# A change to a kernel

A Trainium2 kernel in Tile for eight cores. Each change is traced through the code before it is run; then its result is given, and at the end why.

## The inputs

From the reference program:

~~~python
D_MODEL = 1024
BATCH = 1
SEQ = 1024
DEPTH = 1
RET_HEADS = 4
RET_DK = 128
RET_DV = 256
RET_CHUNK = 128
SWA_HEADS = 8
SWA_KV_HEADS = 2
SWA_DH = 64
WINDOW = 128
D_FF = 4 * D_MODEL
EPS = 1e-6
RET_QK = RET_HEADS * RET_DK
RET_V = RET_HEADS * RET_DV
SWA_Q = SWA_HEADS * SWA_DH
SWA_KV = SWA_KV_HEADS * SWA_DH
IN_SPLITS = (RET_QK, RET_QK, RET_V, RET_V, SWA_Q, SWA_KV, SWA_KV, D_MODEL, D_MODEL)
D_IN = sum(IN_SPLITS)
SPLIT_IDX = tuple(int(i) for i in np.cumsum(IN_SPLITS)[:-1])
MIX_WIDTH = D_MODEL
POOL_WIDTH = MIX_WIDTH // 2
POOL_WINDOWS = (2, 4, 8, 16)
N_POOL_GROUPS = len(POOL_WINDOWS)
POOL_GROUP_WIDTH = POOL_WIDTH // N_POOL_GROUPS
ATTN_WIDTH = MIX_WIDTH - POOL_WIDTH
HEAD_DIM = 64
N_HEADS = ATTN_WIDTH // HEAD_DIM
IN_WIDTH = POOL_WIDTH + 3 * ATTN_WIDTH + N_HEADS
D_FF_2 = 4 * D_MODEL
BLOCK_Q = 128
LN_EPS = 1e-5
NEG_INF = -1e30
ALPHA = float((2.0 * DEPTH) ** 0.25)
BETA = float((8.0 * DEPTH) ** -0.25)
_drawn_inputs = setup_float32
def setup_float32(seed=0):
    out = dict(first_inputs(seed))
    for name, value in second_inputs(seed + 1).items():
        if name != "x":
            out[name + "_2"] = value
    return out
def setup_float32(seed=0):
    import zlib
    import numpy as np
    out = dict(_drawn_inputs(seed))
    spreads = {}
    factors = {'post_mix_norm': 3.557,
     'pre_mlp_norm': 4.133,
     'post_mlp_norm': 4.521,
     'b_f_2': 4.328,
     'pool_scale_2': 3.191,
     'ln2_b_2': 2.667}
    for name, (base, spread) in spreads.items():
        noise = np.random.default_rng([zlib.crc32(name.encode()), seed]).standard_normal(out[name].shape)
        drawn = base * np.exp(spread * noise) if base else spread * noise
        out[name] = __import__('jax').numpy.asarray(drawn.astype(out[name].dtype))
    for name, factor in factors.items():
        out[name] = (out[name] * factor).astype(out[name].dtype)
    return out
def setup_inputs():
    return {k: jnp.asarray(v).astype(jnp.bfloat16) for k, v in setup_float32(0).items()}
~~~

## The kernel

This version passes the check below. Lines that stand in the diff are not repeated here, as marked.

~~~python
import numpy as np
import ml_dtypes
from concourse import mybir
import concourse.bass as bass
BF = mybir.dt.bfloat16
F32 = mybir.dt.float32
AF = mybir.ActivationFunctionType
ALU = mybir.AluOpType
AX = mybir.AxisListType
G8 = [list(range(8))]
EPS = 1e-6
LN_EPS = 1e-5
ALPHA = float(2.0 ** 0.25)
NEG = -1e30
WINS = (2, 4, 8, 16)
def input_shard_spec():
    ax = ("core_a", "core_b", "hbm")
    return {
        "x": (None, ax, None),
        "w_up": (None, None, ax),
        "w_down": (None, ax, None),
        "w_mlp1_2": (None, None, ax),
        "w_mlp2_2": (None, ax, None),
        "sinks": (None, ax),
    }
def _tables():
    bf = ml_dtypes.bfloat16
    i = np.arange(128)
    ident = np.eye(128, dtype=np.float32)
    mqk = np.where(i[None, :] > i[:, None], NEG, 0.0).astype(np.float32)
    mkq = np.ascontiguousarray(mqk.T)
    common = np.concatenate([ident, mqk, mkq], axis=1).astype(bf)
    tri = (i[:, None] <= i[None, :]).astype(np.float32)
    ones = np.ones((128, 128), np.float32)
    fcommon = np.concatenate([tri, ones], axis=1)
    percore_f = np.zeros((8, 128, 131), np.float32)
    percore_b = np.zeros((8, 128, 512 + 1024), np.float32)
    k = np.arange(256)
    dist = i[:, None] + 128 - k[None, :]
    valid = (dist >= 0) & (dist < 128)
    for c in range(8):
        h = c // 2
        lg = np.log(1.0 - 2.0 ** (-5.0 - h))
        dmat = np.where(i[None, :] >= i[:, None], np.exp(-lg * (i[:, None] + 1.0)) * 128 ** -0.5, 0.0)
        percore_f[c, :, :128] = dmat
        percore_f[c, :, 128] = np.exp(lg * (127.0 - i)) * 128 ** -0.5
        percore_f[c, :, 129] = np.exp(lg * (i + 1.0))
        percore_f[c, :, 130] = np.exp(lg * 128.0)
        slope = 2.0 ** (-(c + 1.0))
        tab = np.where(valid, -slope * dist, NEG)
        percore_b[c, :, 0:256] = tab
        tab0 = tab.copy()
        tab0[:, :128] = NEG
        percore_b[c, :, 256:512] = tab0
        for g, w in enumerate(WINS):
            cnt = np.minimum(128.0 * c + i + 1.0, float(w))
            band = ((i[:, None] <= i[None, :]) & (i[:, None] > i[None, :] - w)) / cnt[None, :]
            band = band - ident
            percore_b[c, :, 512 + g * 128:512 + (g + 1) * 128] = band
            if c > 0:
                j = np.arange(16) - 16
                hb = (j[:, None] > i[None, :] - w) / cnt[None, :]
                percore_b[c, (c - 1) * 16:c * 16, 1024 + g * 128:1024 + (g + 1) * 128] = hb
    return common, fcommon, percore_f, percore_b.astype(bf)
def kernel(tc, ins, outs):
    nc = tc.nc
    out = outs[0]
    common, fcommon, percore_f, percore_b = _tables()
    t_common = nc.inline_tensor(common, name="t_common")
    t_fcommon = nc.inline_tensor(fcommon, name="t_fcommon")
    t_pf = nc.inline_tensor(percore_f.reshape(8 * 128, 131), name="t_pf")
    t_pb = nc.inline_tensor(percore_b.reshape(8 * 128, 1536), name="t_pb")
    V, S, P, T = nc.vector, nc.scalar, nc.gpsimd, nc.tensor
    sp = nc.sync
    with tc.sbuf_pool(name="sb", bufs=1) as sb, tc.psum_pool(name="pa", bufs=3) as pa, tc.psum_pool(name="pb", bufs=2) as pb:
        def psA(name, shape=(128, 1024), dt=F32):
            return pa.tile(list(shape), dt, tag="A", name=name)
        def psB(name, shape=(128, 512), dt=F32):
# ... lines 79 to 85 stand in the diff
        V.memset(eps5[:], LN_EPS)
        eps64 = st("eps64", [128, 1], F32)
        V.memset(eps64[:], 4.0 * EPS)
        x0 = st("x0", [128, 1024])
        sp.dma_start(out=x0[:], in_=ins["x"][0])
# ... lines 91 to 151 stand in the diff
        def allgather(name, mine, tag):
            ev = [st(f"{name}{j}", [128, 8] + list(m.shape[1:]), tag=f"{tag}{j}") for j, m in enumerate(mine)]
            with tc.collective(replica_groups=G8, shared_outs=[e[:] for e in ev], sems=len(ev)) as cc:
                for j, (e, m) in enumerate(zip(ev, mine)):
                    n = cc.remote_dma_broadcast_einops(e[:], m[:], remote_sem=cc.sems[j], repeat="R p k t -> S p R k t")
                    cc.wait_inc(cc.sems[j], n, acquire=[e[:]])
            return ev
        def alltoall(name, srcs, dsts):
            with tc.collective(replica_groups=G8, shared_outs=[d[:] for d in dsts], sems=len(dsts)) as cc:
# ... lines 161 to 194 stand in the diff
                for h in range(2):
                    T.matmul(prj[b][:, h * 512:(h + 1) * 512], wq[:, k, b * 128:(b + 1) * 128], xk(k)[:, h * 4:(h + 1) * 4, :], start=(k == 0), stop=(k == 7))
        qT = st("qT", [128, 1024])
        kT = st("kT", [128, 1024])
        qsT = st("qsT", [64, 1024])
        ksT = st("ksT", [64, 1024])
        S.copy(out=qT[:], in_=prj[0][:])
        V.tensor_copy(out=kT[:], in_=prj[1][:])
        S.activation(out=qsT[:], in_=prj[2][0:64, :], func=AF.Copy, scale=0.125)
        V.tensor_copy(out=ksT[:], in_=prj[2][64:128, :])
        vt = st("vt", [128, 8, 128])
        vst = st("vst", [128, 8, 65])
        P.memset(vst[:, :, 64:65], 1.0)
        for r2 in range(4):
            p = psB(f"pv{r2}", (128, 2, 256))
            for rr in range(2):
                for k in range(8):
                    T.matmul(p[:, rr, 0:192], xk(k)[:, 2 * r2 + rr, :], wv[:, k, :], start=(k == 0), stop=(k == 7))
            V.tensor_copy(out=vt[:, 2 * r2:2 * r2 + 2, :], in_=p[:, :, 0:128])
            S.copy(out=vst[:, 2 * r2:2 * r2 + 2, 0:64], in_=p[:, :, 128:192])
        ptile = st("ptile", [128, 8, 128])
        for n4 in range(2):
            p = psB(f"rs{n4}", (128, 4, 128))
            for n in range(4):
                c0 = (n4 * 4 + n) * 128
                T.matmul(p[:, n, :], kT[:, c0:c0 + 128], qT[:, c0:c0 + 128], start=True, stop=True)
            V.tensor_tensor(out=ptile[:, n4 * 4:n4 * 4 + 4, :], in0=p[:], in1=pf[:, 0:128].unsqueeze(1).broadcast_to([128, 4, 128]), op=ALU.mult)
        kdec = st("kdec", [128, 8, 128])
        pk = psB("pk", (128, 8, 128), BF)
        for n in range(8):
            T.transpose(out=pk[:, n, :], in_=kT[:, n * 128:(n + 1) * 128], identity=ident)
        S.activation(out=kdec[:], in_=pk[:], func=AF.Copy, scale=pf[:, 128:129])
        kv = psA("kv", (128, 8, 128))
        for n in range(7):
            T.matmul(kv[:, n, :], kdec[:, n, :], vt[:, n, :], start=True, stop=True)
        stf = st("stf", [128, 7, 128], F32)
        stb = st("stb", [128, 7, 128])
        V.tensor_copy(out=stf[:, 0, :], in_=kv[:, 0, :])
        for n in range(1, 7):
            V.scalar_tensor_tensor(out=stf[:, n, :], in0=stf[:, n - 1, :], scalar=pf[:, 130:131], in1=kv[:, n, :], op0=ALU.mult, op1=ALU.add)
        V.tensor_copy(out=stb[:], in_=stf[:])
        po = psA("po", (128, 8, 128))
        for n in range(8):
            T.matmul(po[:, n, :], ptile[:, n, :], vt[:, n, :], start=True, stop=(n == 0))
            if n:
                T.matmul(po[:, n, :], qT[:, n * 128:(n + 1) * 128], stb[:, n - 1, :], start=False, stop=True)
        o_s = st("o_s", [128, 8, 128])
        V.tensor_scalar(out=o_s[:], in0=po[:], scalar1=pf[:, 129:130], scalar2=None, op0=ALU.mult)
        mx = st("mx", [128, 8], F32)
        nm = st("nm", [128, 8], F32)
        psw = st("psw", [128, 8, 256], tag="uT")
        for i2 in range(2):
            p = psA(f"sw{i2}", (128, 4, 256))
            for ii in range(4):
                i = i2 * 4 + ii
                q_ = qsT[:, i * 128:(i + 1) * 128]
                if i == 0:
                    T.matmul(p[:, ii, :], ident, pbt[:, 256:512], start=True, stop=False)
                    T.matmul(p[:, ii, 128:256], q_, ksT[:, 0:128], start=False, stop=True)
                else:
                    T.matmul(p[:, ii, :], ident, pbt[:, 0:256], start=True, stop=False)
                    T.matmul(p[:, ii, :], q_, ksT[:, (i - 1) * 128:(i + 1) * 128], start=False, stop=True)
            V.tensor_reduce(out=mx[:, i2 * 4:i2 * 4 + 4], in_=p[:], axis=AX.X, op=ALU.max)
            V.tensor_scalar(out=nm[:, i2 * 4:i2 * 4 + 4], in0=mx[:, i2 * 4:i2 * 4 + 4], scalar1=sink[:], scalar2=-1.0, op0=ALU.max, op1=ALU.mult)
            for ii in range(4):
                i = i2 * 4 + ii
                S.activation(out=psw[:, i, :], in_=p[:, ii, :], func=AF.Exp, bias=nm[:, i:i + 1])
        es = st("es", [128, 8], F32)
        S.activation(out=es[:], in_=nm[:], func=AF.Exp, bias=sink[:])
        pswT = st("pswT", [128, 8, 2, 128], tag="pt0")
        for i4 in range(2):
            pt = psB(f"pt{i4}", (128, 4, 2, 128), BF)
            for ii in range(4):
                for j in range(2):
                    T.transpose(out=pt[:, ii, j, :], in_=psw[:, i4 * 4 + ii, j * 128:(j + 1) * 128], identity=ident)
            if i4 == 0:
                V.tensor_copy(out=pswT[:, 0:4], in_=pt[:])
            else:
                S.copy(out=pswT[:, 4:8], in_=pt[:])
        pvs = psA("pvs", (128, 8, 128))
        for i in range(8):
            if i:
                T.matmul(pvs[:, i, 0:65], pswT[:, i, 0, :], vst[:, i - 1, :], start=True, stop=False)
            T.matmul(pvs[:, i, 0:65], pswT[:, i, 1, :], vst[:, i, :], start=(i == 0), stop=True)
        den = st("den", [128, 8], F32)
        V.tensor_tensor(out=den[:], in0=pvs[:, :, 64], in1=es[:], op=ALU.add)
        V.reciprocal(out=den[:], in_=den[:])
        sw_s = st("sw_s", [128, 8, 64])
        V.tensor_tensor(out=sw_s[:], in0=pvs[:, :, 0:64], in1=den[:].unsqueeze(2).broadcast_to([128, 8, 64]), op=ALU.mult)
        sg_s = st("sg_s", [128, 8, 128])
        gt_s = st("gt_s", [128, 8, 256], tag="pt1")
        th = st("th", [128, 2, 128])
        for r2 in range(4):
            p = psB(f"pg{r2}", (128, 2, 256))
            for rr in range(2):
                for k in range(8):
                    T.matmul(p[:, rr, 0:128], xk(k)[:, 2 * r2 + rr, :], wg[:, k, 0:128], start=(k == 0), stop=(k == 7))
# ... lines 292 to 314 stand in the diff
        on = st("on", [128, 1024], tag="xrow")
        for h in range(4):
# ... lines 317 to 326 stand in the diff
        m1 = st("m1", [128, 1024], tag="m1")
        m2 = st("m2", [128, 1024], tag="m2")
        for h in range(2):
            hs = slice(h * 512, (h + 1) * 512)
            for k in range(4):
# ... lines 332 to 341 stand in the diff
            for k in range(8):
                T.matmul(yo[:, hs], mgT[k // 4][:, k % 4, :], wo[:, k, hs], start=(k == 0), stop=(k == 7))
        ss1 = st("ss1", [128, 1], F32)
        S.activation(out=junk[:], in_=yo[:], func=AF.Square, accum_out=ss1[:])
        r1 = st("r1", [128, 1], F32)
        rsqrt(r1[:], ss1[:], 1.0 / 1024, eps6[:])
        x1 = st("x1", [128, 1024], F32, tag="xres0")
        f4 = st("f4t", [128, 1024], F32, tag="f4")
        x1g = st("x1g", [128, 1024], tag="xrow2")
        for h in range(2):
            hs = slice(h * 512, (h + 1) * 512)
# ... lines 353 to 359 stand in the diff
        V.tensor_scalar(out=q2[:], in0=ss2[:], scalar1=1.0 / 1024, scalar2=EPS, op0=ALU.mult, op1=ALU.add)
        c2 = st("c2", [128, 1], F32)
        V.reciprocal(out=c2[:], in_=q2[:])
        def mlp(name, xTm_, wup, wdn, ubias):
            xg_ = allgather(name + "x", xTm_, "xT")
            uT = st(name + "uT", [128, 4, 1024], tag="uT")
            for h in range(2):
# ... lines 367 to 373 stand in the diff
                        S.activation(out=rl[:], in_=pu[f // 2][:, f % 2, :], func=AF.Relu)
# ... lines 375 to 398 stand in the diff
        S.activation(out=junk[:], in_=v1[:], func=AF.Square, accum_out=ss3[:])
        t3 = st("t3", [128, 1], F32)
        V.tensor_scalar(out=t3[:], in0=ss3[:], scalar1=c2[:], scalar2=c2[:], op0=ALU.mult, op1=ALU.mult)
        rsqrt(t3[:], t3[:], 1.0 / 1024, eps6[:])
        V.tensor_tensor(out=t3[:], in0=t3[:], in1=c2[:], op=ALU.mult)
        x2 = st("x2", [128, 1024], F32, tag="xres1")
        f4 = st("f4u", [128, 1024], F32, tag="f4")
        x2b = st("x2b", [128, 1024], tag="xrow")
        for h in range(2):
            hs = slice(h * 512, (h + 1) * 512)
# ... lines 409 to 432 stand in the diff
            return x2T[k // 4][:, k % 4, :]
        pfl = psB("pfl", (128, 8))
        for k in range(8):
            T.matmul(pfl[:], x2k(k), w2b[:, k, 512:520], start=(k == 0), stop=(k == 7))
        fl = st("fl", [128, 8], F32)
        V.tensor_tensor(out=fl[:], in0=pfl[:], in1=bfv[:], op=ALU.add)
        fa = st("fa", [128, 8], F32)
        S.activation(out=fa[:], in_=fl[:], func=AF.Abs)
        S.activation(out=fa[:], in_=fa[:], func=AF.Exp, scale=-1.0)
        S.activation(out=fa[:], in_=fa[:], func=AF.Ln, bias=1.0)
        V.scalar_tensor_tensor(out=lf_s[:].rearrange("p r o -> p (r o)"), in0=fl[:], scalar=0.0, in1=fa[:], op0=ALU.min, op1=ALU.subtract)
        for b in range(3):
            p = psB(f"pq{b}", (128, 8, 64))
            for k in range(8):
                rhs = w2a[:, k, b * 512:(b + 1) * 512] if b < 2 else w2b[:, k, 0:512]
                T.matmul(p[:].rearrange("p r f -> p (r f)"), x2k(k), rhs, start=(k == 0), stop=(k == 7))
            if b == 0:
                S.activation(out=qkv_s[:, :, 0:64], in_=p[:], func=AF.Copy, scale=0.125)
            elif b == 1:
                V.tensor_copy(out=qkv_s[:, :, 64:128], in_=p[:])
            else:
                S.copy(out=qkv_s[:, :, 128:192], in_=p[:])
        qkv_r = st("qkv_r", [128, 8, 192], tag="pt0")
        lf_r = st("lf_r", [128, 8, 1], F32)
        alltoall("a2a3", [qkv_s, lf_s], [qkv_r, lf_r])
        u = st("u", [128, 512])
        pu_ = psB("pu", (128, 512))
        for k in range(8):
            T.matmul(pu_[:], x2k(k), w2c[:, k, :], start=(k == 0), stop=(k == 7))
        V.tensor_copy(out=u[:], in_=pu_[:])
        halo = st("halo", [128, 512])
# ... lines 464 to 469 stand in the diff
        for n in range(1, 8):
            V.tensor_tensor(out=pre[:, n:n + 1], in0=pre[:, n - 1:n], in1=lfr[:, n - 1:n], op=ALU.add)
        pcf = psB("pcf", (128, 8))
        T.matmul(pcf[:], fc[:, 0:128], lfr, start=True, stop=False)
        T.matmul(pcf[:], fc[:, 128:256], pre[:], start=False, stop=True)
        ncf = st("ncf", [128, 8], F32)
        V.tensor_scalar(out=ncf[:], in0=pcf[:], scalar1=-1.0, scalar2=None, op0=ALU.mult)
        ka = st("ka", [128, 8, 72])
        qa = st("qa", [128, 8, 72])
        va = st("va", [128, 8, 65])
        P.memset(va[:, :, 64:65], 1.0)
        P.memset(ka[:, :, 67:72], 1.0)
# ... lines 482 to 488 stand in the diff
        V.tensor_tensor(out=rem[:], in0=ncf[:], in1=ka[:, :, 64], op=ALU.subtract)
        V.tensor_copy(out=ka[:, :, 65], in_=rem[:])
        V.tensor_tensor(out=rem[:], in0=rem[:], in1=ka[:, :, 65], op=ALU.subtract)
        V.tensor_copy(out=ka[:, :, 66], in_=rem[:])
        kTa = st("kTa", [72, 1024], tag="qT")
        qTa = st("qTa", [72, 1024], tag="kT")
        qTb = st("qTb", [72, 1024], tag="qsT")
        ptk = psB("ptk", (128, 8, 128), BF)
        for n in range(8):
            T.transpose(out=ptk[0:72, n, :], in_=ka[:, n, :], identity=ident)
        V.tensor_copy(out=kTa[:], in_=ptk[0:72].rearrange("p a b -> p (a b)"))
        ptq = psB("ptq", (128, 8, 128), BF)
        for n in range(8):
            T.transpose(out=ptq[0:72, n, :], in_=qa[:, n, :], identity=ident)
        S.copy(out=qTa[:], in_=ptq[0:72].rearrange("p a b -> p (a b)"))
        nmx = st("nmx", [128, 8], F32)
        for i in range(8):
            p = psA(f"s{i}")
            w = (i + 1) * 128
            q_ = qTa[:, i * 128:(i + 1) * 128]
            for c0 in range(0, w, 512):
                c1 = min(c0 + 512, w)
                last = c1 == w
                T.matmul(p[:, c0:c1], q_, kTa[:, c0:c1], start=True, stop=not last)
                if last:
                    T.matmul(p[:, i * 128:w], ident, mqk, start=False, stop=True)
            V.tensor_reduce(out=nmx[:, i:i + 1], in_=p[:, 0:w], axis=AX.X, op=ALU.max, negate=True)
        V.tensor_copy(out=qa[:, :, 67], in_=nmx[:])
        rem2 = st("rem2", [128, 8], F32)
        V.tensor_tensor(out=rem2[:], in0=nmx[:], in1=qa[:, :, 67], op=ALU.subtract)
        V.tensor_copy(out=qa[:, :, 68], in_=rem2[:])
        ptq2 = psB("ptq2", (128, 8, 128), BF)
        for n in range(8):
            T.transpose(out=ptq2[0:72, n, :], in_=qa[:, n, :], identity=ident)
        V.tensor_copy(out=qTb[:], in_=ptq2[0:72].rearrange("p a b -> p (a b)"))
        pts = []
        for j in range(8):
            p = psA(f"st{j}")
            w = 1024 - j * 128
            k_ = kTa[:, j * 128:(j + 1) * 128]
            for c0 in range(0, w, 512):
                c1 = min(c0 + 512, w)
                T.matmul(p[:, c0:c1], k_, qTb[:, j * 128 + c0:j * 128 + c1], start=True, stop=(c0 > 0))
                if c0 == 0:
                    T.matmul(p[:, 0:128], ident, mkq, start=False, stop=True)
            ptj = st(f"ptj{j}", [128, w], tag=("vt", "ptile", "kdec", "ksT", "pt1", "stb", "o_s", "sg_s")[j])
            S.activation(out=ptj[:], in_=p[:, 0:w], func=AF.Exp)
            pts.append(ptj)
        pov = psA("pov", (128, 8, 128))
        for i in range(8):
            for j in range(i + 1):
                T.matmul(pov[:, i, 0:65], pts[j][:, (i - j) * 128:(i - j + 1) * 128], va[:, j, :], start=(j == 0), stop=(j == i))
        rec = st("rec", [128, 8], F32)
        V.reciprocal(out=rec[:], in_=pov[:, :, 64])
        at_s = st("at_s", [128, 8, 64])
        V.tensor_tensor(out=at_s[:], in0=pov[:, :, 0:64], in1=rec[:].unsqueeze(2).broadcast_to([128, 8, 64]), op=ALU.mult)
        at_r = st("at_r", [128, 8, 64])
        alltoall("a2a4", [at_s], [at_r])
        dT = st("dT", [128, 4, 128])
        pd = psB("pd", (128, 4, 128))
        for g in range(4):
            gs = slice(g * 128, (g + 1) * 128)
            T.matmul(pd[:, g, :], u[:, gs], pbt[:, 512 + g * 128:640 + g * 128], start=True, stop=False)
            T.matmul(pd[:, g, :], halo[:, gs], pbt[:, 1024 + g * 128:1152 + g * 128], start=False, stop=True)
        V.tensor_copy(out=dT[:], in_=pd[:])
        pp_ = psB("pp", (128, 4, 128))
        plT = st("plT", [128, 4, 128])
# ... lines 556 to 562 stand in the diff
            for k in range(8):
                l = plT[:, k, :] if k < 4 else atT[(k - 4) // 2][:, k % 2, :]
                T.matmul(mix[:, hs], l, wo2[:, k, hs], start=(k == 0), stop=(k == 7))
        def layernorm_stats(name, src_ps, res):
            z = st(name + "z", [128, 1024], F32, tag="f4")
            bs = st(name + "bs", [128, 2, 6], F32)
            for h in range(2):
                hs = slice(h * 512, (h + 1) * 512)
                V.scalar_tensor_tensor(out=z[:, hs], in0=res[:, hs], scalar=ALPHA, in1=src_ps[:, hs], op0=ALU.mult, op1=ALU.add)
                V.bn_stats(out=bs[:, h, :], in_=z[:, hs])
            m = st(name + "m", [128, 2], F32)
            V.bn_aggr(out=m[:], in_=bs[:])
            rs_ = st(name + "rs", [128, 1], F32)
            rsqrt(rs_[:], m[:, 1:2], 1.0, eps5[:])
            return z, m, rs_
        z1, mv1, rs1 = layernorm_stats("ln1", mix, x2)
        x3n = st("x3n", [128, 1024], tag="xrow")
        x3 = st("x3", [128, 1024], F32, tag="xres0")
        x3b = st("x3b", [128, 1024], tag="xrow2")
        V.tensor_scalar(out=x3n[:], in0=z1[:], scalar1=mv1[:, 0:1], scalar2=rs1[:], op0=ALU.subtract, op1=ALU.mult)
# ... lines 583 to 589 stand in the diff
        ob = st("ob", [128, 1024], tag="xrow")
        V.tensor_scalar(out=of[:], in0=z2[:], scalar1=mv2[:, 0:1], scalar2=rs2[:], op0=ALU.subtract, op1=ALU.mult)
        V.tensor_tensor(out=of[:], in0=of[:], in1=l2g[:], op=ALU.mult)
        V.tensor_tensor(out=ob[:], in0=of[:], in1=l2b[:], op=ALU.add)
        oall = st("oall", [128, 8, 1024], tag="r2a")
        with tc.collective(replica_groups=G8, shared_outs=[oall[:]], sems=1) as cc:
            n = cc.remote_dma_broadcast_einops(oall[:], ob[:], remote_sem=cc.sems[0], repeat="R p f -> S p R f")
            cc.wait_inc(cc.sems[0], n, acquire=[oall[:]])
        sp.dma_start(out=out[0].rearrange("(r p) f -> p r f", p=128), in_=oall[:])
~~~

## The check

Each version is built for the chip and then run in the instruction-level simulator with its race detector on. The run must end, and the outputs must be finite and agree with the reference within bounds. A version can fail by a data race, a semaphore race, a deadlock, NaN or inf, wrong values, a read of memory that it has not written, or a refusal by the build. The simulator fills memory that was never written with NaN and refuses most reads of bytes that still belong to an earlier tile. Tile gives a tile its slot at its first write; tiles of one tag take their slots in the order in which the code first writes them, while other ready work may be reordered; a deadlock over slots is found when the kernel is built. The race detector takes semaphore waits and drains, with what follows from them, as order. Queue order serves between TensorE's matmuls and transposes, except in the row-tile case below; on another engine it does not order a compute instruction's write after an earlier compute instruction's read, whatever the distance. It also counts as data races, when nothing orders them, two engines on one PSUM bank and 32-partition quadrant, reads included; two matmuls from different row tiles of one tiling mode into one bank and quadrant; and two Pool instructions in which different Q7 cores both read or both write the same 16 partitions, the cores being counted from each operand's start partition. A wait on an engine's compute instruction covers its earlier compute instructions. Most reads of SBUF or PSUM bytes last written under another tensor's name are refused, padding included.

## Change 1, to the kernel above

~~~diff
--- before.py
+++ after.py
@@ -79,7 +79,17 @@
             return pb.tile(list(shape), dt, tag="B", name=name)
         def st(name, shape, dt=BF, tag=None):
             return sb.tile(list(shape), dt, name=name, tag=tag or name)
-        S.preload_act_table_set("natural_log_exp_and_others")
+        def dep(later, earlier, sync=True):
+            tc.add_manual_dep(later.ins, earlier.ins.name, mybir.DependencyInfo(
+                mybir.DependencyClass.Sync if sync else mybir.DependencyClass.NoSync, mybir.DependencyReason.DATA), reason="order")
+        def load(dst, src, after=None, eng=None):
+            d = (eng or sp).dma_start(out=dst, in_=src)
+            if after is not None:
+                dep(d, after)
+            return d
+        def table_set(name, after):
+            dep(S.preload_act_table_set(name), after, sync=False)
+        S.preload_act_table_set("exp_and_others")
         eps6 = st("eps6", [128, 1], F32)
         V.memset(eps6[:], EPS)
         eps5 = st("eps5", [128, 1], F32)
@@ -91,61 +101,30 @@
         cm = st("cm", [128, 384])
         S.dma_start(out=cm[:], in_=t_common[:])
         ident, mqk, mkq = cm[:, 0:128], cm[:, 128:256], cm[:, 256:384]
-        def bvec(name, src, n=1024, eng=None, tag=None):
+        def bvec(name, src, n=1024, eng=None, tag=None, after=None):
             t = st("bv_" + name, [128, n], tag=tag)
-            (eng or sp).dma_start(out=t[:], in_=src.partition_broadcast(128))
+            load(t[:], src.partition_broadcast(128), after, eng)
             return t
         gpre = bvec("gpre", ins["pre_mix_norm"][0], eng=S)
         pid = sp.partition_id()
         hid = pid // 2
         gid = pid // 4
         w_in = ins["w_in"][0].rearrange("(k p) n -> p k n", p=128)
-        w_qkv = {}
-        def wslice(name, off, n, tile=None, o=0):
-            sp.dma_start(out=tile[:, :, o:o + n], in_=w_in[:, :, bass.ds(off, n)])
-        wall = st("wall", [128, 8, 1024], tag="r1")
+        wall = st("wall", [128, 8, 1024], tag="rg1")
         wq = wall[:, :, 0:384]
-        wslice("q", hid * 128, 128, wq, 0)
-        wslice("k", hid * 128 + 512, 128, wq, 128)
-        wslice("qs", pid * 64 + 3072, 64, wq, 256)
-        wslice("ks", gid * 64 + 3584, 64, wq, 320)
         wv = wall[:, :, 384:576]
-        wslice("v", pid * 128 + 1024, 128, wv, 0)
-        wslice("vs", gid * 64 + 3712, 64, wv, 128)
         wg = wall[:, :, 576:960]
-        wslice("g", pid * 128 + 2048, 128, wg, 0)
-        wslice("gr", pid * 128 + 3840, 128, wg, 128)
-        wslice("gs", pid * 128 + 4864, 128, wg, 256)
+        def wslice(dst, off, n, o, after=None):
+            load(dst[:, :, o:o + n], w_in[:, :, bass.ds(off, n)], after)
+        wslice(wq, hid * 128, 128, 0)
+        wslice(wq, hid * 128 + 512, 128, 128)
+        wslice(wq, pid * 64 + 3072, 64, 256)
+        wslice(wq, gid * 64 + 3584, 64, 320)
         pf = st("pf", [128, 131], F32)
-        sp.dma_start(out=pf[:], in_=t_pf[bass.ds(pid * 128, 128), :])
         pbt = st("pbt", [128, 1536])
-        sp.dma_start(out=pbt[:], in_=t_pb[bass.ds(pid * 128, 128), :])
         fc = st("fc", [128, 256], F32)
-        sp.dma_start(out=fc[:], in_=t_fcommon[:])
         sinkb = st("sinkb", [128, 1])
-        sp.dma_start(out=sinkb[:], in_=ins["sinks"][0].partition_broadcast(128))
         sink = st("sink", [128, 1], F32)
-        V.tensor_copy(out=sink[:], in_=sinkb[:])
-        wro = st("wro", [128, 8, 1024], tag="r2a")
-        sp.dma_start(out=wro[:], in_=ins["w_ret_out"][0].rearrange("(k p) n -> p k n", p=128))
-        wso = st("wso", [128, 4, 1024], tag="r2b")
-        sp.dma_start(out=wso[:], in_=ins["w_swa_out"][0].rearrange("(k p) n -> p k n", p=128))
-        wo = st("wo", [128, 8, 1024], tag="r2c")
-        sp.dma_start(out=wo[:], in_=ins["w_out"][0].rearrange("(k p) n -> p k n", p=128))
-        gpost = bvec("gpost", ins["post_mix_norm"][0])
-        wup1 = st("wup1", [128, 8, 512])
-        sp.dma_start(out=wup1[:], in_=ins["w_up"][0].rearrange("(k p) n -> p k n", p=128))
-        wdn1 = st("wdn1", [128, 4, 1024])
-        sp.dma_start(out=wdn1[:], in_=ins["w_down"][0].rearrange("(k p) n -> p k n", p=128))
-        gpm = bvec("gpm", ins["pre_mlp_norm"][0])
-        gpo = bvec("gpo", ins["post_mlp_norm"][0])
-        bfv = bvec("bfv", ins["b_f_2"][0], 8)
-        pw = st("pw", [128, 4, 128])
-        sp.dma_start(out=pw[:], in_=ins["pool_w_2"][0].rearrange("g c d -> c g d"))
-        psc = st("psc", [128, 4])
-        sp.dma_start(out=psc[:], in_=ins["pool_scale_2"][0].rearrange("(g p) -> p g", p=128))
-        pscf = st("pscf", [128, 4], F32)
-        V.tensor_copy(out=pscf[:], in_=psc[:])
         def rsqrt(o, i, scale, epst):
             S.activation(out=o, in_=i, func=AF.Ln, scale=scale, bias=epst)
             S.activation(out=o, in_=o, func=AF.Exp, scale=-0.5)
@@ -161,34 +140,61 @@
                 for j, (s_, d) in enumerate(zip(srcs, dsts)):
                     n = cc.remote_dma_broadcast_einops(d[:], s_[:], remote_sem=cc.sems[j], rearrange="R p S f -> S p R f")
                     cc.wait_inc(cc.sems[j], n, acquire=[d[:]])
-        def transpose_rows(name, src, nblk, tag=None):
+        def transpose_rows(name, src, nblk, tag=None, parts=2):
             p = psB(name + "_ps", (128, nblk, 128), BF)
-            h = nblk // 2
+            h = nblk // parts
             res = []
-            for j in range(2):
+            for j in range(parts):
                 t = st(f"{name}{j}", [128, h, 128], tag=f"{tag or name}{j}")
                 for k in range(h):
                     T.transpose(out=p[:, j * h + k, :], in_=src[:, (j * h + k) * 128:(j * h + k + 1) * 128], identity=ident)
-                if j == 0:
-                    V.tensor_copy(out=t[:], in_=p[:, 0:h, :])
+                if j % 2 == 0:
+                    ev = V.tensor_copy(out=t[:], in_=p[:, j * h:(j + 1) * h, :])
                 else:
-                    S.copy(out=t[:], in_=p[:, h:nblk, :])
+                    ev = S.copy(out=t[:], in_=p[:, j * h:(j + 1) * h, :])
                 res.append(t)
+            res.append(ev)
             return res
         junk = st("junk", [128, 1024], tag="junk")
         ss = st("ss", [128, 1], F32)
         S.activation(out=junk[:], in_=x0[:], func=AF.Square, accum_out=ss[:])
         xg = st("xg", [128, 1024], F32, tag="f4")
         V.tensor_tensor(out=xg[:], in0=x0[:], in1=gpre[:], op=ALU.mult)
+        nhalf = st("nhalf", [128, 1], F32)
+        P.memset(nhalf[:], -0.5)
         r0 = st("r0", [128, 1], F32)
-        rsqrt(r0[:], ss[:], 1.0 / 1024, eps6[:])
+        P.tensor_scalar(out=r0[:], in0=ss[:], scalar1=1.0 / 1024, scalar2=EPS, op0=ALU.mult, op1=ALU.add)
+        P.tensor_tensor(out=r0[:], in0=r0[:], in1=nhalf[:], op=ALU.pow)
         xn = st("xn", [128, 1024], tag="xrow")
         V.tensor_scalar(out=xn[:], in0=xg[:], scalar1=r0[:], scalar2=None, op0=ALU.mult)
-        xTm = transpose_rows("xTm", xn, 8)
+        *xTm, m0 = transpose_rows("xTm", xn, 8, parts=4)
         xT = allgather("xT", xTm, "xT")
         def xk(k):
-            return xT[k // 4][:, :, k % 4, :]
-        S.preload_act_table_set("exp_and_others")
+            return xT[k // 2][:, :, k % 2, :]
+        wslice(wv, pid * 128 + 1024, 128, 0, m0)
+        wslice(wv, gid * 64 + 3712, 64, 128, m0)
+        load(sinkb[:], ins["sinks"][0].partition_broadcast(128), m0)
+        V.tensor_copy(out=sink[:], in_=sinkb[:])
+        load(pf[:], t_pf[bass.ds(pid * 128, 128), :], m0)
+        load(pbt[:], t_pb[bass.ds(pid * 128, 128), :], m0)
+        wslice(wg, pid * 128 + 2048, 128, 0, m0)
+        wslice(wg, pid * 256 + 3840, 256, 128, m0)
+        wro = st("wro", [128, 8, 1024], tag="r2a")
+        wso = st("wso", [128, 4, 1024], tag="r2b")
+        wo = st("wo", [128, 8, 1024], tag="r2c")
+        w_ = ins["w_swa_out"][0].rearrange("(k p) n -> p k n", p=128)
+        load(wso[:], w_, m0)
+        w_ = ins["w_ret_out"][0].rearrange("(k p) n -> p k n", p=128)
+        load(wro[:, 0:4], w_[:, 0:4], m0)
+        load(wro[:, 4:8], w_[:, 4:8], m0)
+        gpost = bvec("gpost", ins["post_mix_norm"][0], after=m0)
+        gpm = bvec("gpm", ins["pre_mlp_norm"][0], after=m0)
+        gpo = bvec("gpo", ins["post_mlp_norm"][0], after=m0)
+        bfv = bvec("bfv", ins["b_f_2"][0], 8, after=m0)
+        load(fc[:], t_fcommon[:], m0)
+        w_ = ins["w_out"][0].rearrange("(k p) n -> p k n", p=128)
+        load(wo[:, 0:4], w_[:, 0:4], m0)
+        load(wo[:, 4:8], w_[:, 4:8], m0)
         prj = [psA(f"prj{b}") for b in range(3)]
         for k in range(8):
             for b in range(3):
@@ -292,23 +298,23 @@
             t = st(f"th{r2}", [128, 2, 128], tag=f"th{r2 % 2}")
             S.activation(out=t[:], in_=p[:, :, 0:128], func=AF.Tanh, scale=0.5)
             V.scalar_tensor_tensor(out=sg_s[:, 2 * r2:2 * r2 + 2, :], in0=t[:], scalar=1.0, in1=p[:, :, 0:128], op0=ALU.add, op1=ALU.mult)
+        o_r = st("o_r", [128, 8, 128])
+        sw_r = st("sw_r", [128, 8, 64])
+        sg_r = st("sg_r", [128, 8, 128])
+        alltoall("a2a1", [o_s, sg_s, sw_s], [o_r, sg_r, sw_r])
         for r2 in range(4):
             p = psB(f"pgt{r2}", (128, 2, 256))
             for rr in range(2):
                 for k in range(8):
                     T.matmul(p[:, rr, :], xk(k)[:, 2 * r2 + rr, :], wg[:, k, 128:384], start=(k == 0), stop=(k == 7))
-            S.activation(out=gt_s[:, 2 * r2:2 * r2 + 2, :], in_=p[:], func=AF.Tanh, scale=0.5)
-        S.preload_act_table_set("natural_log_exp_and_others")
-        o_r = st("o_r", [128, 8, 128])
-        sw_r = st("sw_r", [128, 8, 64])
-        sg_r = st("sg_r", [128, 8, 128])
+            lt = S.activation(out=gt_s[:, 2 * r2:2 * r2 + 2, :], in_=p[:], func=AF.Tanh, scale=0.5)
+        table_set("natural_log_exp_and_others", lt)
         gt_r = st("gt_r", [128, 8, 256], tag="pt0")
-        alltoall("a2a1", [o_s, sw_s, sg_s], [o_r, sw_r, sg_r])
         alltoall("a2a2", [gt_s], [gt_r])
         bst = st("bst", [128, 4, 6], F32)
         mv = st("mv", [128, 4, 2], F32)
         for h in range(4):
-            V.bn_stats(out=bst[:, h, :], in_=o_r[:, 2 * h:2 * h + 2, :])
+            mB = V.bn_stats(out=bst[:, h, :], in_=o_r[:, 2 * h:2 * h + 2, :])
             V.bn_aggr(out=mv[:, h, :], in_=bst[:, h, :])
         rst = st("rst", [128, 4], F32)
         rsqrt(rst[:], mv[:, :, 1], 4.0, eps64[:])
@@ -317,10 +323,19 @@
             V.tensor_scalar(out=on[:, h * 256:(h + 1) * 256], in0=o_r[:, 2 * h:2 * h + 2, :], scalar1=mv[:, h, 0:1], scalar2=rst[:, h:h + 1], op0=ALU.subtract, op1=ALU.mult)
         ret = st("ret", [128, 1024], tag="xrow2")
         V.tensor_tensor(out=ret[:], in0=on[:], in1=sg_r[:].rearrange("p r f -> p (r f)"), op=ALU.mult)
-        retT = transpose_rows("retT", ret, 8, tag="rowT")
-        swT = transpose_rows("swT", sw_r[:].rearrange("p r f -> p (r f)"), 4)
+        wup1 = st("wup1", [128, 8, 512])
+        load(wup1[:], ins["w_up"][0].rearrange("(k p) n -> p k n", p=128), mB)
+        wdn1 = st("wdn1", [128, 4, 1024])
+        load(wdn1[:], ins["w_down"][0].rearrange("(k p) n -> p k n", p=128), mB)
+        wo2 = st("wo2", [128, 8, 1024], tag="rg1")
+        w_ = ins["w_out_2"][0].rearrange("(k p) n -> p k n", p=128)
+        load(wo2[:, 0:4], w_[:, 0:4], mB)
+        load(wo2[:, 4:8], w_[:, 4:8], mB)
+        *retT, _ = transpose_rows("retT", ret, 8, tag="rowT")
+        *swT, _ = transpose_rows("swT", sw_r[:].rearrange("p r f -> p (r f)"), 4)
         sgm = st("sgm", [128, 8, 256], tag="uT")
         V.tensor_scalar(out=sgm[:], in0=gt_r[:], scalar1=0.5, scalar2=0.5, op0=ALU.mult, op1=ALU.add)
+        sgf = sgm[:].rearrange("p r f -> p (r f)")
         yr = psA("yr")
         ys = psA("ys")
         mg = st("mg", [128, 1024], tag="xrow")
@@ -332,10 +347,10 @@
                 T.matmul(ys[:, hs], swT[k // 2][:, k % 2, :], wso[:, k, hs], start=(k == 0), stop=(k == 3))
             for k in range(8):
                 T.matmul(yr[:, hs], retT[k // 4][:, k % 4, :], wro[:, k, hs], start=(k == 0), stop=(k == 7))
-            V.tensor_tensor(out=m2[:, hs].rearrange("p (r f) -> p r f", f=128), in0=ys[:, hs].rearrange("p (r f) -> p r f", f=128), in1=sgm[:, 4 * h:4 * h + 4, 128:256], op=ALU.mult)
-            V.tensor_tensor(out=m1[:, hs].rearrange("p (r f) -> p r f", f=128), in0=yr[:, hs].rearrange("p (r f) -> p r f", f=128), in1=sgm[:, 4 * h:4 * h + 4, 0:128], op=ALU.mult)
+            V.tensor_tensor(out=m2[:, hs], in0=ys[:, hs], in1=sgf[:, 1024 + h * 512:1536 + h * 512], op=ALU.mult)
+            V.tensor_tensor(out=m1[:, hs], in0=yr[:, hs], in1=sgf[:, h * 512:512 + h * 512], op=ALU.mult)
             V.tensor_tensor(out=mg[:, hs], in0=m1[:, hs], in1=m2[:, hs], op=ALU.add)
-        mgT = transpose_rows("mgT", mg, 8, tag="rowT")
+        *mgT, _ = transpose_rows("mgT", mg, 8, tag="rowT")
         yo = psA("yo")
         for h in range(2):
             hs = slice(h * 512, (h + 1) * 512)
@@ -353,7 +368,21 @@
             V.scalar_tensor_tensor(out=f4[:, hs], in0=yo[:, hs], scalar=r1[:], in1=gpost[:, hs], op0=ALU.mult, op1=ALU.mult)
             V.tensor_tensor(out=x1[:, hs], in0=f4[:, hs], in1=x0[:, hs], op=ALU.add)
             V.tensor_tensor(out=x1g[:, hs], in0=x1[:, hs], in1=gpm[:, hs], op=ALU.mult)
-        x1T = transpose_rows("x1T", x1g, 8, tag="mT")
+        *x1T, mC = transpose_rows("x1T", x1g, 8, tag="mT", parts=4)
+        w2 = ins["w_in_2"][0].rearrange("(k p) n -> p k n", p=128)
+        w2a = st("w2a", [128, 8, 1024], tag="r2a")
+        w2b = st("w2b", [128, 8, 520], tag="r2b")
+        w2c = st("w2c", [128, 8, 512], tag="r2c")
+        load(w2b[:], w2[:, :, 1536:2056], mC)
+        load(w2a[:, 0:4], w2[:, 0:4, 512:1536], mC)
+        load(w2a[:, 4:8], w2[:, 4:8, 512:1536], mC)
+        load(w2c[:], w2[:, :, 0:512], mC)
+        pw = st("pw", [128, 4, 128])
+        load(pw[:], ins["pool_w_2"][0].rearrange("g c d -> c g d"), mC)
+        psc = st("psc", [128, 4])
+        load(psc[:], ins["pool_scale_2"][0].rearrange("(g p) -> p g", p=128), mC)
+        pscf = st("pscf", [128, 4], F32)
+        V.tensor_copy(out=pscf[:], in_=psc[:])
         ss2 = st("ss2", [128, 1], F32)
         S.activation(out=junk[:], in_=x1[:], func=AF.Square, accum_out=ss2[:])
         q2 = st("q2", [128, 1], F32)
@@ -367,7 +396,7 @@
                 pu = [psA(f"{name}u{h}{a}", (128, 2, 512)) for a in range(2)]
                 for k in range(8):
                     for f in range(4):
-                        T.matmul(pu[f // 2][:, f % 2, :], wup[:, k, f * 128:(f + 1) * 128], xg_[k // 4][:, h * 4:(h + 1) * 4, k % 4, :], start=(k == 0), stop=(k == 7))
+                        T.matmul(pu[f // 2][:, f % 2, :], wup[:, k, f * 128:(f + 1) * 128], xg_[k // 2][:, h * 4:(h + 1) * 4, k % 2, :], start=(k == 0), stop=(k == 7))
                 for f in range(4):
                     rl = st(f"{name}rl{f}", [128, 512], tag=f"rl{f}")
                     if ubias is None:
@@ -375,24 +404,24 @@
                     else:
                         S.activation(out=rl[:], in_=pu[f // 2][:, f % 2, :], func=AF.Relu, bias=ubias[:, f:f + 1])
                     V.tensor_tensor(out=uT[:, f, h * 512:(h + 1) * 512], in0=rl[:], in1=rl[:], op=ALU.mult)
-            part = [st(f"{name}pt{c}", [128, 8, 512], tag=f"pt{c}") for c in range(2)]
-            recv = [st(f"{name}rv{c}", [128, 8, 512], tag=f"xT{c}") for c in range(2)]
-            for c in range(2):
-                for s2 in range(4):
-                    p = psA(f"{name}d{c}{s2}", (128, 2, 512))
-                    for s in range(2):
+            part = [st(f"{name}pt{c}", [128, 8, 256], tag=f"pt{c}") for c in range(4)]
+            recv = [st(f"{name}rv{c}", [128, 8, 256], tag=f"xT{c}") for c in range(4)]
+            v = psA(name + "v")
+            for c in range(4):
+                cs = slice(c * 256, (c + 1) * 256)
+                for s4 in range(2):
+                    p = psA(f"{name}d{c}{s4}", (128, 4, 256))
+                    for s in range(4):
+                        so = (s4 * 4 + s) * 128
                         for f in range(4):
-                            so = (s2 * 2 + s) * 128
-                            T.matmul(p[:, s, :], uT[:, f, so:so + 128], wdn[:, f, c * 512:(c + 1) * 512], start=(f == 0), stop=(f == 3))
-                    if s2 % 2 == 0:
-                        V.tensor_copy(out=part[c][:, s2 * 2:s2 * 2 + 2, :], in_=p[:])
-                    else:
-                        S.copy(out=part[c][:, s2 * 2:s2 * 2 + 2, :], in_=p[:])
+                            T.matmul(p[:, s, :], uT[:, f, so:so + 128], wdn[:, f, cs], start=(f == 0), stop=(f == 3))
+                    V.tensor_copy(out=part[c][:, s4 * 4:s4 * 4 + 2, :], in_=p[:, 0:2])
+                    S.copy(out=part[c][:, s4 * 4 + 2:s4 * 4 + 4, :], in_=p[:, 2:4])
             alltoall(name + "rs", part, recv)
-            v = psA(name + "v")
-            for c in range(2):
+            for c in range(4):
+                cs = slice(c * 256, (c + 1) * 256)
                 for r in range(8):
-                    T.matmul(v[:, c * 512:(c + 1) * 512], ident, recv[c][:, r, :], start=(r == 0), stop=(r == 7))
+                    T.matmul(v[:, cs], ident, recv[c][:, r, :], start=(r == 0), stop=(r == 7))
             return v
         v1 = mlp("ma", x1T, wup1, wdn1, None)
         ss3 = st("ss3", [128, 1], F32)
@@ -409,24 +438,11 @@
             V.scalar_tensor_tensor(out=f4[:, hs], in0=v1[:, hs], scalar=t3[:], in1=gpo[:, hs], op0=ALU.mult, op1=ALU.mult)
             V.tensor_tensor(out=x2[:, hs], in0=f4[:, hs], in1=x1[:, hs], op=ALU.add)
             V.tensor_copy(out=x2b[:, hs], in_=x2[:, hs])
-        x2T = transpose_rows("x2T", x2b, 8, tag="rowT")
-        w2 = ins["w_in_2"][0].rearrange("(k p) n -> p k n", p=128)
-        w2a = st("w2a", [128, 8, 1024], tag="r2a")
-        sp.dma_start(out=w2a[:], in_=w2[:, :, 512:1536])
-        wo2 = st("wo2", [128, 8, 1024], tag="r1")
-        sp.dma_start(out=wo2[:], in_=ins["w_out_2"][0].rearrange("(k p) n -> p k n", p=128))
-        w2b = st("w2b", [128, 8, 520], tag="r2b")
-        sp.dma_start(out=w2b[:], in_=w2[:, :, 1536:2056])
-        w2c = st("w2c", [128, 8, 512], tag="r2c")
-        sp.dma_start(out=w2c[:], in_=w2[:, :, 0:512])
-        wup2 = st("wup2", [128, 8, 512], tag="wup1")
-        sp.dma_start(out=wup2[:], in_=ins["w_mlp1_2"][0].rearrange("(k p) n -> p k n", p=128))
-        wdn2 = st("wdn2", [128, 4, 1024], tag="wdn1")
-        sp.dma_start(out=wdn2[:], in_=ins["w_mlp2_2"][0].rearrange("(k p) n -> p k n", p=128))
-        l1g = bvec("l1g", ins["ln1_g_2"][0], tag="bv_gpre")
-        l1b = bvec("l1b", ins["ln1_b_2"][0], tag="bv_gpost")
-        l2g = bvec("l2g", ins["ln2_g_2"][0], tag="bv_gpm")
-        l2b = bvec("l2b", ins["ln2_b_2"][0], tag="bv_gpo")
+        *x2T, _ = transpose_rows("x2T", x2b, 8, tag="rowT")
+        l1g = bvec("l1g", ins["ln1_g_2"][0], tag="bv_gpre", after=mC)
+        l1b = bvec("l1b", ins["ln1_b_2"][0], tag="bv_gpost", after=mC)
+        l2g = bvec("l2g", ins["ln2_g_2"][0], tag="bv_gpm", after=mC)
+        l2b = bvec("l2b", ins["ln2_b_2"][0], tag="bv_gpo", after=mC)
         qkv_s = st("qkv_s", [128, 8, 192], tag="stf")
         lf_s = st("lf_s", [128, 8, 1], F32)
         def x2k(k):
@@ -464,6 +480,8 @@
         with tc.collective(replica_groups=G8, shared_outs=[halo[:]], sems=1) as cc:
             n = cc.remote_dma_broadcast_einops(halo[:], u[112:128, :], remote_sem=cc.sems[0], repeat="R p f -> S (R p) f")
             cc.wait_inc(cc.sems[0], n, acquire=[halo[:]])
+        wup2 = st("wup2", [128, 8, 512], tag="wup1")
+        wdn2 = st("wdn2", [128, 4, 1024], tag="wdn1")
         lfr = lf_r[:].rearrange("p r o -> p (r o)")
         pre = st("pre", [128, 8], F32)
         V.memset(pre[:, 0:1], 0.0)
@@ -482,7 +500,9 @@
         P.memset(qa[:, :, 64:72], 0.0)
         P.memset(qa[:, :, 64:67], 1.0)
         P.tensor_copy(out=qa[:, :, 0:64], in_=qkv_r[:, :, 0:64])
-        V.tensor_copy(out=ka[:, :, 0:64], in_=qkv_r[:, :, 64:128])
+        mD = V.tensor_copy(out=ka[:, :, 0:64], in_=qkv_r[:, :, 64:128])
+        load(wup2[:], ins["w_mlp1_2"][0].rearrange("(k p) n -> p k n", p=128), mD)
+        load(wdn2[:], ins["w_mlp2_2"][0].rearrange("(k p) n -> p k n", p=128), mD)
         P.tensor_copy(out=va[:, :, 0:64], in_=qkv_r[:, :, 128:192])
         rem = st("rem", [128, 8], F32)
         V.tensor_copy(out=ka[:, :, 64], in_=ncf[:])
@@ -556,7 +576,7 @@
         for g in range(4):
             T.matmul(pp_[:, g, :], pw[:, g, :], dT[:, g, :], start=True, stop=True)
             S.activation(out=plT[:, g, :], in_=pp_[:, g, :], func=AF.Copy, scale=pscf[:, g:g + 1])
-        atT = transpose_rows("atT", at_r[:].rearrange("p r f -> p (r f)"), 4)
+        *atT, _ = transpose_rows("atT", at_r[:].rearrange("p r f -> p (r f)"), 4)
         mix = psA("mix")
         for h in range(2):
             hs = slice(h * 512, (h + 1) * 512)
@@ -583,7 +603,7 @@
         V.tensor_tensor(out=x3[:], in0=x3n[:], in1=l1g[:], op=ALU.mult)
         V.tensor_tensor(out=x3[:], in0=x3[:], in1=l1b[:], op=ALU.add)
         V.tensor_copy(out=x3b[:], in_=x3[:])
-        x3T = transpose_rows("x3T", x3b, 8, tag="mT")
+        *x3T, _ = transpose_rows("x3T", x3b, 8, tag="mT", parts=4)
         v2 = mlp("mb", x3T, wup2, wdn2, None)
         z2, mv2, rs2 = layernorm_stats("ln2", v2, x3)
         of = st("of", [128, 1024], F32, tag="xres1")
~~~

### Trace

1. Hunks in order.
- Helpers `dep`, `load`, `table_set`; the first table set becomes `exp_and_others`.
- `wall` takes tag `rg1` in place of `r1`; its `q`/`k` slices load at once. The other early loads leave this place.
- `transpose_rows` gains `parts` and returns its last evacuation. `r0` is computed on Pool with `nhalf`. `xT` becomes four tiles, tags `xT0..3`. The moved loads follow `m0`.
- `wg` takes a 256-wide gate slice. `a2a1` moves ahead of the `pgt` loop and its operands are reordered. The `natural_log` table set follows `lt`.
- `wup1`, `wdn1`, `wo2` load after `mB`; gates are read through `sgf`.
- `x1T` has four parts; `w2a/b/c`, `pw`, `psc` load after `mC`.
- `mlp`: `part`/`recv` become four tiles each, `d` tiles (128,4,256), `v` created earlier.
- `l1g..l2b` follow `mC`; `wup2`/`wdn2` follow `mD`; `atT`, `x3T` are unpacked.

2. Pool `r0`. `P.tensor_scalar(out=r0, in0=ss, scalar1=1/1024, scalar2=EPS, mult, add)` is followed by `P.tensor_tensor(..., in1=nhalf, op=ALU.pow)`. All operands are [128,1] F32 in SBUF, starting at partition 0, so GpSimd's lack of a PSUM port is not touched. The Trainium skill warns that consecutive Pool instructions are no barrier between Q7 cores; here each core reads only the 16 partitions it wrote, and Tile places semaphores for the dependency. `nhalf` is filled by `P.memset` first; `ss` comes from ScalarE's `accum_out`. The value is (ss/1024+EPS)^-0.5, the old rsqrt. The Trainium skill does not say whether Pool takes `pow`; this stays a residual doubt.

3. `transpose_rows` with parts=4. h=2: j=0 copies `p[:,0:2]` on V, j=1 `p[:,2:4]` on S, j=2 on V, j=3 `p[:,6:8]` on S. The bf16 tile is 2 KiB, one bank. Do V and S collide in it? Tile serializes any two engines on one bank within a tensor, so they take turns. Transpose starts clear bits only, and nothing accumulates. With parts=2 and nblk=8 the slices are the old ones; with nblk=4, h=2, also old. Every caller unpacks the extra element: `*xTm, m0`, `*retT, _`, `*swT, _`, `*mgT, _`, `*x1T, mC`, `*x2T, _`, `*atT, _`, `*x3T, _`.

4. `xk(k)` = `xT[k//2][:, :, k%2, :]`: k=0 gives tile 0 block 0, k=3 tile 1 block 1, k=7 tile 3 block 1. Tile j holds blocks 2j and 2j+1, so it matches. `mlp` reads `xg_[k//2][:, h*4:(h+1)*4, k%2, :]`, [128,4,128] = 512 columns; both callers pass four parts. `allgather` sizes `sems=len(ev)` = 4 and waits on each.

5. Loads after `m0`. `m0` is the j=3 `S.copy`, which needs `xn`, whose inputs are `x0`, `gpre` and `cm`, none loaded behind `m0`. Does a DMA wait on something that waits for it? No. `wv`, `sinkb`, `pf`, `pbt`, `wg` are each written by a printed `load` before their first reader in code, and `sink` is copied after `sinkb`. Offsets: the last `wg` slice for pid 7 is 1792+3840=5632 to 5888, which equals `D_IN`. The slice fills `wg[:,:,128:384]`.

6. Gate layout. Core c now computes columns 256c..256c+255 of the joined 2048 gates. After `a2a2`, `gt_r[:, r, :]` holds columns 256r onward; flattening gives the first gate in 0:1024 and the second in 1024:2048. For h=0, `m2` reads 1024:1536 and `m1` 0:512; for h=1, 1536:2048 and 512:1024. The old code paired `ys` with the second gate (4864) and `yr` with the first, so values agree.

7. `a2a1`: sources `[o_s, sg_s, sw_s]`, destinations `[o_r, sg_r, sw_r]`; shapes pair 128, 128, 64. `sg_s` is complete after the `th` loop above. `gt_s` is not an operand, so moving the `pgt` loop below loses nothing.

8. Table sets. Square, Copy, Exp and Tanh precede the switch, and `exp_and_others` holds exp and tanh, with cheap functions as filler. The new rsqrt on Pool removes the only early Ln. `rst` needs Ln after `table_set`; later Ln and Exp live in the second set. The preload carries a NoSync edge from `lt`, both on ScalarE. By the Trainium skill, loads required for an activation are placed by the back end, so another order would cost only time.

9. Slots under `rg1`. The old `r1` was also the default tag of `r1 = st("r1",[128,1])`. With `wo2` now written before `r1` and read until `mix`, sharing would block `r1`. The new tag `rg1` appears only on `wall` and `wo2`, so `r1` has its own slot. `wo2` must await `wall`'s last reader, `wg[:, k, 128:384]` in `pgt3`; those matmuls need `xT`, loaded `wg` and a B slot, none of which waits for `wo2`. No cycle, even if the SP queue stalls there.

10. `mB` is `bn_stats` at h=3, dependent on `o_r`. `wup1` and `wdn1` have no earlier tenant. `mC` is the last `S.copy` of `x1T`: `wro`, `wso` and `wo` were consumed by `yr`, `ys`, `yo` before it, so `w2a`, `w2b`, `w2c` find `r2a..c` draining. `l1b`/`l2g` reuse `gpost`/`gpm`, read ahead of `mC`; `l2b` awaits `gpo`'s read in the `x2` loop, which needs no later load. `wup2`/`wdn2` follow `mD`, the `ka` copy from `qkv_r`; the previous tenants were read in `ma`, long finished, and `mb` comes later.

11. `mlp` down projection. `p` is (128,4,256) F32, two banks: s=0,1 in the first, s=2,3 in the second. For c=0, s4=0: s=0 runs f=0..3 to its stop before s=1 starts, so the bank-wide clear hits a finished sum. For c=3, s4=1, so=512..896, covering blocks 4..7. V evacuates `p[:,0:2]` and S `p[:,2:4]`: separate banks, disjoint parts of `part[c]` (4..5 and 6..7). No conflict.

12. `v`. Is a slot held while eight `d` tiles cycle? `v = psA(...)` comes early, but its first write is the `ident` matmul after `alltoall`; the slot is given then, so three A slots serve. `v[:, cs]`: c=0 and c=1 share a bank now. Group c=0 runs r=0..7 before c=1's `start`; c=1 clears bits of finished data only. TensorE queue order keeps the groups apart as written.

13. Correction of detail to step 12: the danger would be interleaving, since the Trainium skill says a second `first_mm` in an open bank makes the first group overwrite. The loops nest r inside c, and Tile keeps queue order for two TensorE instructions on a bank, which closes it.

14. Tags `pt0..3`, `xT0..3`. Each tile is 8*256*2 = 4096 bytes; `pswT`, `gt_r`, `gt_s` are 4096 and the rest of those tags smaller. Two 8 KiB slots become four 4 KiB slots, so growth is only `nhalf` and the split-off `r1`. First-write order: `pswT`, `gt_r`, `part0`, `qkv_r`, `part0`; and `gt_s`, `part1`, `ptj4`, `part1`. Each earlier tenant has its last reader before the next write. `recv` over `xg_` needs the up matmuls finished, which `part` already requires locally; peers are handled through `shared_outs`, whose inner workings are not printed.

15. Weighing. No race, unwritten read, slot cycle or wrong index was found. The riskiest new access is `v`'s four groups in two banks, closed by `for r in range(8)` inside `for c in range(4)`; the residual risks are Pool's `pow` and the builder's taking of the manual edges. The forecast is a pass.

Verdict before the run: it passes the check (chance of passing: 80 in 100).

### Result

The version passed the check.

## Why change 1 passed

A near version deadlocked:

~~~text
concourse.bass_interp.DeadlockException: Deadlock detected!
Tile r1_762 (needed by I-763, InstActivation from kernel.py::129) is waiting for a slot of tag 'r1' (without tag= or offset=, a tile's tag is its name) of pool 'sb' (bufs=1); all of that tag's slots are held by wo2_668.
If the tiles on a line above must be live at the same time, raise bufs= for their tag or give some of them another tag.
Core 0, ins I-764, InstActivation from kernel.py::130 deadlocked waiting for instruction I-763, InstActivation from kernel.py::129 to complete in instruction I-764
[cut]
~~~

From that version to this one:

~~~diff
--- before.py
+++ after.py
@@ -111,5 +111,5 @@
         gid = pid // 4
         w_in = ins["w_in"][0].rearrange("(k p) n -> p k n", p=128)
-        wall = st("wall", [128, 8, 1024], tag="r1")
+        wall = st("wall", [128, 8, 1024], tag="rg1")
         wq = wall[:, :, 0:384]
         wv = wall[:, :, 384:576]
@@ -328,5 +328,5 @@
         wdn1 = st("wdn1", [128, 4, 1024])
         load(wdn1[:], ins["w_down"][0].rearrange("(k p) n -> p k n", p=128), mB)
-        wo2 = st("wo2", [128, 8, 1024], tag="r1")
+        wo2 = st("wo2", [128, 8, 1024], tag="rg1")
         w_ = ins["w_out_2"][0].rearrange("(k p) n -> p k n", p=128)
         load(wo2[:, 0:4], w_[:, 0:4], mB)
~~~

The place most likely to break was the early prefetch of `wo2`. The change moves its loads from after the first MLP to just after `mB`, ahead in code of `r1 = st("r1", [128, 1], F32)`. That call gives no tag, and `st` uses `tag or name`, so `r1` has tag `r1`. The pool `sb` has `bufs=1`.

In the near version `wall` and `wo2` carried tag `r1` as well. `wo2` is written first and read last by the `mix` matmuls. Those need `x2`, which needs `x1`, which needs `f4`, scaled by `r1`. So `r1` waits for a slot that `wo2` frees only after `r1` has been used. The message names this wait and its holder: `r1_762` waits for tag `r1`, held by `wo2_668`. The code gives the rest of the cycle.

Here `wall` and `wo2` use `rg1`, and `r1` keeps its own slot. For its slot `wo2` needs only `wall` released, whose last readers are the `pgt` matmuls over `wg[:, k, 128:384]`; these do not wait for `wo2`.

In the kernel before the change the three shared the tag safely: `wall`, then `r1`, then `wo2`, each finished with before the next was written. The rule comes from the message, the code and the section on the check: one slot per tag, granted at first write in code order. Found at build, the cycle yields no program, so nothing reaches a chip.

The trace in hindsight. The forecast was right. Step 9 decided it: it named the default tag of `r1`, the early write of `wo2` and its reads until `mix`. Step 14 is false in "the rest of those tags smaller": the gathered tiles on `xT0` to `xT3` are `[128, 8, 2, 128]` in bf16, also 4096 bytes. The slots stay at 4 KiB, so its count of the growth stands. Step 5 wrongly lists `cm` among the inputs of `xn`: `cm` supplies `ident` to the transposes that `m0` evacuates, so `m0` still needs it and the conclusion holds. The pass settles for the simulator and build the doubts left in steps 2 and 15, `pow` on Pool and the manual edges. Step 14 left `shared_outs` unread, and step 8 relied on the skill for the placing of table loads.

To carry over. When a prefetch moves a tile's first write earlier and its tag has one slot, list every tile of its tag, including untagged ones whose name equals that tag, and check that none written later must be used before the prefetched tile's last reader.
